# A change to a kernel

A Trainium2 kernel in Tile for eight cores. Each change is traced through the code before it is run; then its result is given, and at the end why.

## The inputs

From the reference program:

~~~python
D_MODEL = 1024
BATCH = 1
SEQ = 1024
DEPTH = 1
HEAD_DIM = 64
BLOCK_Q = 128
N_SB_HEADS = 4
DIL_PATTERNS = ((128, 1), (512, 4), (2048, 16))
N_DIL_GROUPS = len(DIL_PATTERNS)
N_DIL_HEADS = 4
N_FOX_HEADS = 4
N_DIFF_HEADS = 4
DIFF_QK_DIM = HEAD_DIM // 2
N_BRANCH = 4
BRANCH_WIDTH = 4 * HEAD_DIM
D_FF = 4 * D_MODEL
RMS_EPS = 1e-6
N_ALIBI = N_DIL_GROUPS * N_DIL_HEADS + N_DIFF_HEADS
SB_W = N_SB_HEADS * HEAD_DIM
DIL_W = N_DIL_GROUPS * N_DIL_HEADS * HEAD_DIM
FOX_W = N_FOX_HEADS * HEAD_DIM
DIFF_QK_W = N_DIFF_HEADS * 2 * DIFF_QK_DIM
DIFF_V_W = N_DIFF_HEADS * HEAD_DIM
GATE_W = N_BRANCH * D_MODEL
SPLIT_SIZES = (SB_W,) * 3 + (DIL_W,) * 3 + (FOX_W,) * 3 + (N_FOX_HEADS,) + (DIFF_QK_W, DIFF_QK_W, DIFF_V_W) + (GATE_W,)
D_IN = sum(SPLIT_SIZES)
SPLIT_OFFSETS = tuple(sum(SPLIT_SIZES[:i + 1]) for i in range(len(SPLIT_SIZES) - 1))
kernel_name = 'hybrid_gated_four_mixer_decoder'
_drawn_inputs = setup_float32
def setup_float32(seed: int = 0) -> dict:
    key = jax.random.key(0)
    ks = jax.random.split(key, 16)
    nrm = lambda k, shape, scale: jax.random.normal(k, shape, jnp.float32) * scale
    return {
        'x': nrm(ks[0], (BATCH, SEQ, D_MODEL), 1.0),
        'mix_norm_g': 1.0 + nrm(ks[1], (DEPTH, D_MODEL), 0.05),
        'w_in': nrm(ks[2], (DEPTH, D_MODEL, D_IN), D_MODEL ** -0.5),
        'b_forget': jax.random.uniform(ks[3], (DEPTH, N_FOX_HEADS), jnp.float32, 1.0, 4.0),
        'lambda_q1': nrm(ks[4], (DEPTH, DIFF_QK_DIM), 0.1),
        'lambda_k1': nrm(ks[5], (DEPTH, DIFF_QK_DIM), 0.1),
        'lambda_q2': nrm(ks[6], (DEPTH, DIFF_QK_DIM), 0.1),
        'lambda_k2': nrm(ks[7], (DEPTH, DIFF_QK_DIM), 0.1),
        'diff_norm_g': 1.0 + nrm(ks[8], (DEPTH, HEAD_DIM), 0.05),
        'w_branch': nrm(ks[9], (DEPTH, N_BRANCH, BRANCH_WIDTH, D_MODEL), BRANCH_WIDTH ** -0.5),
        'w_out': nrm(ks[10], (DEPTH, D_MODEL, D_MODEL), D_MODEL ** -0.5),
        'mlp_norm_g': 1.0 + nrm(ks[11], (DEPTH, D_MODEL), 0.05),
        'w_up': nrm(ks[12], (DEPTH, D_MODEL, D_FF), D_MODEL ** -0.5),
        'w_down': nrm(ks[13], (DEPTH, D_FF, D_MODEL), D_FF ** -0.5),
        'final_norm_g': 1.0 + nrm(ks[14], (D_MODEL,), 0.05),
    }
def setup_float32(seed=0):
    import zlib
    import numpy as np
    out = dict(_drawn_inputs(seed))
    spreads = {}
    factors = {'lambda_k1': 3.351, 'lambda_q2': 6.506, 'lambda_k2': 6.227, 'diff_norm_g': 2.957}
    for name, (base, spread) in spreads.items():
        noise = np.random.default_rng([zlib.crc32(name.encode()), seed]).standard_normal(out[name].shape)
        drawn = base * np.exp(spread * noise) if base else spread * noise
        out[name] = __import__('jax').numpy.asarray(drawn.astype(out[name].dtype))
    for name, factor in factors.items():
        out[name] = (out[name] * factor).astype(out[name].dtype)
    return out
def setup_inputs():
    return {k: jnp.asarray(v).astype(jnp.bfloat16) for k, v in setup_float32(0).items()}
~~~

## The kernel

This version passes the check below. Parts that the changes do not touch are left out, as marked.

~~~python
import numpy as np
import ml_dtypes
from concourse import mybir, bass
from concourse.replica_groups import get_dma_mask_from_physical, logical_to_physical_core_id
from concourse.libnrt import PhysicalAddress
AF = mybir.ActivationFunctionType
AL = mybir.AluOpType
AX = mybir.AxisListType
BF = mybir.dt.bfloat16
# ... lines 10 to 17 stand in the diff
def _masks():
    out = np.zeros((2, 128, len(MASKS), 128), np.float32)
    a = np.arange(128)
    row, col = a[:, None], a[None, :]
    for r in range(2):
        def put(n, v):
# ... lines 24 to 52 stand in the diff
        put("MONE", -np.ones((128, 128)))
    return _bf(out.reshape(2, 128, -1))
def _pieces(v):
    v = np.asarray(v, np.float64)
    hi = v.astype(ml_dtypes.bfloat16).astype(np.float64)
    mid = (v - hi).astype(ml_dtypes.bfloat16).astype(np.float64)
    lo = (v - hi - mid).astype(ml_dtypes.bfloat16).astype(np.float64)
    return [hi, mid, lo]
def _augs():
    q = np.zeros((8, 7, 6, 512))
    k = np.zeros((8, 7, 8, 512))
    i = np.arange(512)
    cls1 = np.concatenate([c + 2 * np.arange(256) for c in range(2)])
    cls2 = np.concatenate([c + 8 * np.arange(64) for c in range(8)])
# ... lines 67 to 91 left out
def kernel(tc, ins, outs):
    nc = tc.nc
    pe, act, dve, pool, sp = nc.tensor, nc.scalar, nc.vector, nc.gpsimd, nc.sync
    ET = mybir.EngineType
    GROUP = [list(range(8))]
    c_mask = nc.inline_tensor(_masks(), name="c_mask")
    c_id = nc.inline_tensor(_bf(np.eye(128)), name="c_id")
# ... lines 99 to 102 left out
    c_ab = nc.inline_tensor(np.array([[[-1.0, 0.0]], [[0.0, -1.0]]], np.float32), name="c_ab")
    w_in = ins["w_in"][0].rearrange("(k p) c -> p k c", p=128)
    DS = 32 ** -0.5
    with tc.sbuf_pool(name="cst", bufs=1) as cp, tc.sbuf_pool(name="main", bufs=1) as mp, \
            tc.psum_pool(name="ps", bufs=1) as pp:
        def bank(shape, dt=F32, name="T", tag="T"):
            return pp.tile(shape, dt, name=name, tag=tag, bufs={"T": 3, "O": 1, "gp": 2, "S": 2}[tag])
        def mt(shape, dt, name, off, bufs=1, tag=None):
            return mp.tile(shape, dt, name=name, tag=tag or name, bufs=bufs, offset=int(off * KB))
        xt = mt([128, 4, 1024], BF, "xt", 0)
        idt = cp.tile([128, 128], BF, name="idt")
        ident = idt[:]
# ... lines 115 to 121 stand in the diff
        act.dma_start(out=idt[:], in_=c_id[:, :])
        xv = ins["x"][0].rearrange("(j i r) d -> r j i d", r=2, i=128)
        for j in range(4):
            sp.dma_start(out=xt[:, j, :], in_=xv[bass.ds(pr, 1), j].rearrange("o i d -> (o i) d"))
        def wcol(dst, base):
            sp.dma_start(out=dst, in_=w_in[:, :, bass.ds(ph * 64 + base, 64)])
        for s, base in enumerate((512, 2304, 3584, 4356)):
            wcol(WV[:, :, s * 64:(s + 1) * 64], base)
        sp.dma_start(out=WV[:, :, 256:257], in_=w_in[:, :, bass.ds(ph + 3840, 1)])
        bases = (0, 3072, 256, 3328, 768, 3844, 1536, 4100, 1024, 1280, 1792, 2048, 2560, 2816)
        for s in (2, 3, 6, 7, 0, 1, 4, 5, 8, 9, 10, 11, 12, 13):
            wcol(W[:, :, s, :], bases[s])
        bfg = cp.tile([128, 1], BF, name="bfg")
        sp.dma_start(out=bfg[:], in_=ins["b_forget"][0:1, bass.ds(ph, 1)].broadcast_to([128, 1]))
        fc = cp.tile([128, 132], F32, name="fc")
        sp.dma_start(out=fc[:], in_=c_f[:, :])
# ... lines 138 to 146 stand in the diff
        sp.dma_start(out=KA[64:71].rearrange("p s c -> p (s c)"),
                     in_=c_ak[bass.ds(pid, 1)].rearrange("o p f -> (o p) f"))
        mk = cp.tile([128, len(MASKS), 128], BF, name="mk")
        def M(n, w=1):
            return mk[:, MI[n]:MI[n] + w, :].rearrange("p m c -> p (m c)")
        lamv = cp.tile([128, 4, 32], BF, name="lamv")
        for n, nm_ in enumerate(("lambda_q1", "lambda_k1", "lambda_q2", "lambda_k2")):
            sp.dma_start(out=lamv[:, n, :], in_=ins[nm_][0:1, :].broadcast_to([128, 32]))
        dg = cp.tile([128, 64], BF, name="dg")
        sp.dma_start(out=dg[:], in_=ins["diff_norm_g"][0:1, :].broadcast_to([128, 64]))
        g2T = cp.tile([128, 8], BF, name="g2T")
        sp.dma_start(out=g2T[:], in_=ins["mlp_norm_g"][0].rearrange("(k p) -> p k", p=128))
        xl = cp.tile([128, 1024], BF, name="xl")
        xlv = ins["x"][0].rearrange("(c i r) d -> c r i d", r=2, i=64)
        for p in range(2):
            sp.dma_start(out=xl[p * 64:(p + 1) * 64, :],
                         in_=xlv[bass.ds(pid, 1), p].rearrange("o i d -> (o i) d"))
        ar = act.partition_id()
# ... lines 165 to 168 left out
        def spin(n):
            for m in range(n):
                pe.matmul(bank([128, 512], name="spin", tag=("O", "gp")[m % 2])[:], lhsT=zero[:, 0:128], rhs=zero[:], start=True, stop=True)
# ... lines 172 to 182 left out
        hT = mt([128, 8, 512], BF, "hT", 34.25)
# ... lines 184 to 194 left out
        def scale(t):
# ... lines 196 to 236 left out
        def zstep(S):
            j0 = S % 4
# ... lines 239 to 246 left out
        act.activation(KA[0:64, 0, :], ps[64:128, :], AF.Copy)
        ps = proj(3, "S")
        dve.tensor_copy(KA[0:64, 2, :], ps[0:64, :])
        dve.tensor_copy(KA[0:64, 1, :], ps[64:128, :])
        moves = [(KA[0:64, 3:6, :], KA[0:64, 0:3, :]), (SBK[:, 1, :], SBK[:, 0, :]),
                 (Vt[:, 4:8], Vt[:, 0:4]), (fl[:, 4:8], fl[:, 0:4])]
        with tc.collective(replica_groups=GROUP, shared_outs=[m[0] for m in moves], sems=1, stream="pair") as cc:
            for arm in tc.SwitchCoreId([ET.Pool], n=512):
                peer = logical_to_physical_core_id(arm.logical ^ 1, arm.node_id_4)
                pa = PhysicalAddress.from_phys(peer, node_id=arm.node_id_4)
                mask = get_dma_mask_from_physical(int(arm) % 128, peer)
                for dst, src in moves:
                    cc.remote_dma(dst, src, remote_sem=cc.sems[0], pid=pa.pnc, routing_id=pa.rid, dma_engine_mask=mask)
            cc.wait_inc(cc.sems[0], 16 * len(moves), acquire=[m[0] for m in moves])
        ps = proj(0)
        act.activation(SBQ[:], ps[0:64, :], AF.Copy, scale=0.125)
# ... lines 263 to 269 stand in the diff
        dve.tensor_scalar(QA[32:64, 2, :], ps[96:128, :], DS, None, AL.mult)
        zstep(0)
        zstep(1)
        ps = proj(4)
        dve.tensor_scalar(QA[0:64, 4, :].rearrange("p (c m) -> p c m", c=2), perm(ps[0:64, :], 2), 0.125, None, AL.mult)
        dve.tensor_scalar(QA[0:64, 5, :].rearrange("p (c m) -> p c m", c=8), perm(ps[64:128, :], 8), 0.125, None, AL.mult)
# ... lines 276 to 278 left out
        pool.tensor_scalar(nbf[:], bfg[:], -1.0, None, AL.mult)
        fsp = cp.tile([128, 8], F32, name="fsp")
        act.activation(fsp[:], fl[:], AF.Softplus, scale=-1.0, bias=nbf[:])
        ps = proj(5)
        dve.tensor_copy(KA[0:64, 6, :].rearrange("p (c m) -> p c m", c=2), perm(ps[0:64, :], 2))
        dve.tensor_copy(KA[0:64, 7, :].rearrange("p (c m) -> p c m", c=8), perm(ps[64:128, :], 8))
# ... lines 285 to 318 left out
        wbr = mt([128, 2, 4, 1024], BF, "wbr", 142.75)
# ... lines 320 to 324 left out
        sp.dma_start(out=wo[:], in_=ins["w_out"][0].rearrange("(k p) d -> p k d", p=128))
        g3 = cp.tile([128, 1024], BF, name="g3")
        sp.dma_start(out=g3[:], in_=ins["final_norm_g"].rearrange("(o d) -> o d", o=1).broadcast_to([128, 1024]))
        wupv = ins["w_up"][0].rearrange("(k p) (f c) -> f p k c", p=128, c=512)
        wdnv = ins["w_down"][0].rearrange("(f q p) d -> f p q d", p=128, q=4)
        wup, wdn = [None] * 8, [None] * 8
        for f, off in ((5, 158.75), (6, 166.75), (0, 0), (1, 8), (2, 16), (3, 24), (4, 58.25)):
# ... lines 332 to 335 left out
        for j in range(1, 4):
            w = 512 - 128 * j
            pool.tensor_tensor(sp2[:, off2[j]:off2[j] + w], spt[:, j, 0:w], spt[:, 4 + j, 0:w], AL.add)
        lp = cp.tile([128, 2, 32], F32, name="lp")
        pool.tensor_tensor(lp[:], lamv[:, 0:4:2, :], lamv[:, 1:4:2, :], AL.mult)
        ls = cp.tile([128, 2], F32, name="ls")
        dve.tensor_reduce(ls[:], lp[:], AX.X, AL.add)
        le = cp.tile([128, 2], F32, name="le")
        act.activation(le[:], ls[:], AF.Exp)
        nlam = cp.tile([128, 1], F32, name="nlam")
        pool.tensor_tensor(nlam[:], le[:, 1:2], le[:, 0:1], AL.subtract)
        pool.tensor_scalar(nlam[:], nlam[:], -0.2, None, AL.add)
        dg8 = cp.tile([128, 64], F32, name="dg8")
        pool.tensor_scalar(dg8[:], dg[:], 0.8, None, AL.mult)
        nm = cp.tile([128, 6, 4], BF, name="nm")
        nmp = cp.tile([128, 3, 2, 2], BF, name="nmp")
# ... lines 352 to 358 stand in the diff
                pe.matmul(mr[0:1, j * 128:(j + 1) * 128], lhsT=nm[:, slot, j:j + 1], rhs=ident, start=True, stop=True)
            return mr
# ... lines 361 to 384 stand in the diff
        def smax_dil():
            for j in range(4):
                S = bank([128, 512], name="S", tag="S")
                f0 = 0 if j else 64
                view = S[:, 0:384].rearrange("p (o c) -> p o c", o=2)[:, :, f0:192]
                keys = KA[0:71, 2:6:3, :][:, :, max(0, 128 * j - 64):128 * j + 128]
# ... lines 391 to 410 stand in the diff
            act.activation(mrow[:], m0[0:1, :], AF.Copy)
            m1 = maxrow(4)
            dve.tensor_tensor(mrow[:].rearrange("o (m c) -> o m c", c=2), mrow[:].rearrange("o (m c) -> o m c", c=2),
                              m1[0:1, :].rearrange("o (c m) -> o m c", c=2), AL.min)
            m2 = maxrow(5)
            dve.tensor_tensor(mrow[:].rearrange("o (m c) -> o m c", c=8), mrow[:].rearrange("o (m c) -> o m c", c=8),
                              m2[0:1, :].rearrange("o (c m) -> o m c", c=8), AL.min)
            dve.tensor_copy(QA[64:65, 3, :], mrow[:])
            act.activation(QA[64:65, 4, :].rearrange("o (c m) -> o c m", c=2), perm(mrow[:], 2), AF.Copy)
            dve.tensor_copy(QA[64:65, 5, :].rearrange("o (c m) -> o c m", c=8), perm(mrow[:], 8))
        def newP():
            return mt([128, 512], BF, "PT", 97.75, bufs=5)
        def pv_dense(O, P, S, mix, n):
            j0 = S % 4
# ... lines 425 to 459 stand in the diff
                    pe.matmul(T[:, 0:w], lhsT=M(tri), rhs=spt[:, 4 * o2 + j0, 0:w], start=False, stop=j0 == 3 and o2 == 1)
                for j2 in range(j0 + 1, 4):
                    w2 = 512 - 128 * j2
                    pe.matmul(T[:, (j2 - j0) * 128:w], lhsT=M("MONE"), rhs=sp2[:, off2[j2]:off2[j2] + w2],
# ... lines 464 to 497 stand in the diff
                if s < 8:
                    j0 = s % 4
                    w = 192 if j0 < 3 else 128
                    pe.matmul(D[0:65, j0 * 128:j0 * 128 + w], lhsT=Vt[:, s, 1, 0:65], rhs=P[:, 0:w],
                              start=s == 0, stop=False, skip_group_check=True)
                    return
                b = s - 8
                c, mb = b // 2, b % 2
                w = 256 if mb == 0 else 128
                od1 = D[0:65, :].rearrange("v (m c) -> v c m", c=2)
                od2 = D[0:65, :].rearrange("v (m c) -> v c m", c=8)
                pe.matmul(od1[:, c, mb * 128:mb * 128 + w], lhsT=V12[:, 0, b, 0:65], rhs=P[:, 0:w],
# ... lines 510 to 518 stand in the diff
                    if k == 7:
                        act.activation(G[:, :, d, :], gp[:].rearrange("p (s i) -> p s i", s=8), AF.Tanh, scale=0.5)
                    if k % 2 == 1:
# ... lines 522 to 576 stand in the diff
            pool.tensor_tensor(dss[:], dss[:], mhalf[:, 0:4], AL.pow)
            yield
# ... lines 579 to 671 stand in the diff
        st = cp.tile([128, 8], F32, name="st")
        scr = mt([128, 1024], BF, "scr", 100.75)
        def resid(half):
            c = slice(half * 512, half * 512 + 512)
# ... lines 676 to 700 stand in the diff
            act.activation(scr[:, c], x1[:, c], AF.Square, accum_out=st[:, half:half + 1])
        dve.tensor_tensor(st[:, 2:3], st[:, 0:1], st[:, 1:2], AL.add)
        dve.tensor_scalar(st[:, 2:3], st[:, 2:3], 1.0 / 1024, 1e-6, AL.mult, AL.add)
# ... lines 704 to 718 stand in the diff
        for n, c in enumerate((slice(0, 512), slice(512, 768), slice(768, 1024))):
            for f in range(8):
                for q in range(4):
                    pe.matmul(dn[n][:], lhsT=aT[:, f, q, :], rhs=wdn[f][:, q, c],
                              start=f == 0 and q == 0, stop=f == 7 and q == 3)
            dve.scalar_tensor_tensor(x1[:, c], dn[n][:], st[:, 3:4], x1[:, c], AL.mult, AL.add)
            act.activation(scr[:, c], x1[:, c], AF.Square, accum_out=st[:, 4 + n:5 + n])
            dve.tensor_tensor(x1[:, c], x1[:, c], g3[:, c], AL.mult)
        dve.tensor_reduce(st[:, 7:8], st[:, 4:7], AX.X, AL.add)
        dve.tensor_scalar(st[:, 7:8], st[:, 7:8], 1.0 / 1024, 1e-6, AL.mult, AL.add)
        pool.tensor_tensor(st[:, 7:8], st[:, 7:8], mhalf[:, 0:1], AL.pow)
        parts = [slice(c * 256, c * 256 + 256) for c in range(4)]
        for n, c in enumerate(parts):
            if n % 2 == 0:
                dve.tensor_scalar(of[:, c], x1[:, c], st[:, 7:8], None, AL.mult)
# ... lines 734 to 737 left out
        with tc.collective(replica_groups=GROUP, shared_outs=[og[:]], sems=4) as cc:
            for arm in tc.SwitchCoreId([ET.Pool], n=512):
# ... lines 740 to 742 left out
                mask = get_dma_mask_from_physical(int(arm) % 128, root)
                for n, c in enumerate(parts):
                    cc.remote_dma(og[:, rank, c], of[:, c], remote_sem=cc.sems[n], pid=pa.pnc, routing_id=pa.rid,
                                  dma_engine_mask=mask)
                if rank == 0:
# ... lines 748 to 751 left out
                    for n, c in enumerate(parts):
                        cc.wait_inc(cc.sems[n], total, acquire=[og[:, :, c]])
# ... lines 754 to 758 left out
~~~

## The check

Each version is built for the chip and then run in the instruction-level simulator with its race detector on. The run must end, and the outputs must be finite and agree with the reference within bounds. A version can fail by a data race, a semaphore race, a deadlock, NaN or inf, wrong values, a read of memory that it has not written, or a refusal by the build. The simulator fills memory that was never written with NaN and refuses most reads of bytes that still belong to an earlier tile. Tile gives a tile its slot at its first write; tiles of one tag take their slots in the order in which the code first writes them, while other ready work may be reordered; a deadlock over slots is found when the kernel is built. The race detector takes semaphore waits and drains, with what follows from them, as order. Queue order serves between TensorE's matmuls and transposes, except in the row-tile case below; on another engine it does not order a compute instruction's write after an earlier compute instruction's read, whatever the distance. It also counts as data races, when nothing orders them, two engines on one PSUM bank and 32-partition quadrant, reads included; two matmuls from different row tiles of one tiling mode into one bank and quadrant; and two Pool instructions in which different Q7 cores both read or both write the same 16 partitions, the cores being counted from each operand's start partition. A wait on an engine's compute instruction covers its earlier compute instructions. Most reads of SBUF or PSUM bytes last written under another tensor's name are refused, padding included.

## Change 1, to the kernel above

~~~diff
--- before.py
+++ after.py
@@ -10,8 +10,9 @@
 F32 = mybir.dt.float32
 NEG = -1.0e30
 KB = 1024
-MASKS = ["SC0", "SC1", "TC0", "TC1", "ST0", "ST1", "SN0", "SN1", "D0S", "D0S_", "D0S__", "D0T", "D0T_", "D0T__",
-         "D1Sp", "D1Sd", "D1Td", "D1Tp", "D2S", "D2T", "UGE", "UOX", "UXO", "MONE"]
+MASKS = ["Z0", "Z1", "Z2", "SC0", "Z3", "Z4", "Z5", "SC1", "TC0", "TC1", "ST0", "ST1", "SN0", "SN1",
+         "D0S", "D0S_", "D0S__", "D0T", "D0T_", "D0T__", "D1Sp", "D1Sd", "D1Td", "D1Tp", "D2T", "D2S",
+         "UGE", "UOX", "UXO", "MONE"]
 MI = {n: i for i, n in enumerate(MASKS)}
 def _bf(a):
     return np.asarray(a, dtype=np.float32).astype(ml_dtypes.bfloat16)
@@ -24,29 +25,31 @@
             out[r, :, MI[n], :] = v
         def neg(ok):
             return np.where(ok, 0.0, NEG)
+        def cap(ok):
+            return np.where(ok, -NEG, 0.0)
         d0s, d0t = [], []
         for o in range(2):
             kr = r if o == 0 else 1 - r
             dS = 2 * (row - col) + r - kr
             dT = -2 * (row - col) + r - kr
             put(f"SC{o}", neg(dS >= 0))
-            put(f"TC{o}", neg(dT >= 0))
+            put(f"TC{o}", cap(dT >= 0))
             put(f"ST{o}", (dT > 0).astype(np.float32))
-            put(f"SN{o}", neg(dT > 0))
+            put(f"SN{o}", cap(dT > 0))
             kk = np.arange(-64, 128)[None, :]
             dd = 2 * (row - kk) + r - kr
             d0s.append(neg((dd >= 0) & (dd <= 128)))
             qq = np.arange(0, 192)[None, :]
             dd = 2 * (qq - row) + r - kr
-            d0t.append(neg((dd >= 0) & (dd <= 128)))
+            d0t.append(cap((dd >= 0) & (dd <= 128)))
         out[r, :, MI["D0S"]:MI["D0S"] + 3, :] = np.concatenate(d0s, 1).reshape(128, 3, 128)
         out[r, :, MI["D0T"]:MI["D0T"] + 3, :] = np.concatenate(d0t, 1).reshape(128, 3, 128)
         put("D1Sd", neg(row >= col))
         put("D1Sp", neg(col >= row))
-        put("D1Td", neg(col >= row))
-        put("D1Tp", neg(row >= col))
+        put("D1Td", cap(col >= row))
+        put("D1Tp", cap(row >= col))
         put("D2S", neg((row // 64 == col // 64) & (row >= col)))
-        put("D2T", neg((row // 64 == col // 64) & (col >= row)))
+        put("D2T", cap((row // 64 == col // 64) & (col >= row)))
         put("UGE", -(row >= col).astype(np.float32))
         put("UXO", -(2 * row + 1 - r >= 2 * col + r).astype(np.float32))
         put("UOX", -(2 * row + r >= 2 * col + 1 - r).astype(np.float32))
@@ -115,7 +118,8 @@
         gT = cp.tile([128, 8], BF, name="gT")
         W = mt([128, 8, 14, 64], BF, "W", 16)
         WV = mt([128, 8, 257], BF, "WV", 30)
-        WG = mt([128, 8, 1024], BF, "WG", 42.25)
+        WG = mt([128, 8, 768], BF, "WG", 42.25)
+        WG2 = mt([128, 8, 256], BF, "WG2", 54.25)
         pid = sp.partition_id()
         pr, ph = pid % 2, pid // 2
         act.dma_start(out=gT[:], in_=ins["mix_norm_g"][0].rearrange("(k p) -> p k", p=128))
@@ -138,9 +142,9 @@
         identf, upper = fc[:, 0:128], fc[0:4, 128:132]
         ab = cp.tile([4, 2], F32, name="ab")
         sp.dma_start(out=ab[:], in_=c_ab[bass.ds(pr, 1)].rearrange("a o c -> (a o) c").broadcast_to([4, 2]))
-        QA = mt([128, 6, 512], BF, "QA", 66.25)
-        SBQ = mt([64, 512], BF, "SBQ", 72.25)
-        KA = mt([128, 8, 512], BF, "KA", 73.25)
+        QA = mt([128, 6, 512], BF, "QA", 74.25)
+        SBQ = mt([64, 512], BF, "SBQ", 80.25)
+        KA = mt([128, 8, 512], BF, "KA", 66.25)
         SBK = mt([64, 2, 512], BF, "SBK", 81.25)
         sp.dma_start(out=QA[64:71].rearrange("p s c -> p (s c)"),
                      in_=c_aq[bass.ds(pid, 1)].rearrange("o p f -> (o p) f"))
@@ -263,7 +267,8 @@
         dve.tensor_scalar(QA[0:64, 0, :], ps[64:128, :], 0.125, None, AL.mult)
         act.dma_start(out=mk[:].rearrange("p m c -> p (m c)"),
                       in_=c_mask[bass.ds(ar % 2, 1)].rearrange("o p f -> (o p) f"))
-        act.dma_start(out=WG[:], in_=w_in[:, :, bass.ds((ar // 2) * 1024 + 4612, 1024)])
+        act.dma_start(out=WG[:], in_=w_in[:, :, bass.ds((ar // 2) * 1024 + 4612, 768)])
+        act.dma_start(out=WG2[:], in_=w_in[:, :, bass.ds((ar // 2) * 1024 + 5380, 256)])
         ps = proj(2)
         dve.tensor_scalar(QA[0:64, 3, :], ps[0:64, :], 0.125, None, AL.mult)
         dve.tensor_scalar(QA[0:32, 1, :], ps[64:96, :], DS, None, AL.mult)
@@ -352,7 +357,16 @@
         mrow = cp.tile([1, 512], F32, name="mrow")
         Y = mt([128, 4, 4, 64], BF, "Y", 118.75)
         rec = cp.tile([128, 4, 4], F32, name="rec")
-        G = mt([128, 8, 8, 64], BF, "G", 102.75)
+        G = mt([128, 8, 6, 64], BF, "G", 102.75)
+        junk = cp.tile([128, 512], BF, name="junk")
+        tm = cp.tile([128, 4], F32, name="tm")
+        MZ = M("Z0", 8).rearrange("p (o c) -> p o c", o=2)
+        def masked_max(out, scores, mask, init=3.0e38):
+            n = [int(v) for v in scores.shape[1:]]
+            jk = junk[:, 0:int(np.prod(n))]
+            if len(n) == 2:
+                jk = jk.rearrange("p (a b) -> p a b", a=n[0])
+            dve.tensor_tensor_reduce(jk, scores, mask, -1.0, init, AL.add, AL.min, out)
         def maxrow(slot):
             mr = bank([1, 512], name="mr")
             for j in range(4):
@@ -361,24 +375,24 @@
         def smax_dense(slot, ks):
             for j in range(4):
                 w = (j + 1) * 128
+                m = MZ[:, :, 512 - w:512]
                 S = None
                 for o in range(2):
                     if S is None or j >= 2:
                         S, c = bank([128, 512], name="S", tag="S"), 0
                     k0 = (ks + 3 * o) * 512
                     pe.matmul(S[:, c:c + w], lhsT=QA[0:71, slot, j * 128:(j + 1) * 128], rhs=KF[0:71, k0:k0 + w],
-                              start=c == 0, stop=False, skip_group_check=True)
+                              start=c == 0, stop=o == 1 or j >= 2, skip_group_check=True)
                     c += w
-                    pe.matmul(S[:, c - 128:c], lhsT=ident, rhs=M(f"SC{o}"), start=False, stop=o == 1 or j >= 2,
-                              skip_group_check=True)
-                    if j >= 2:
-                        dve.tensor_reduce(nmp[:, slot, j - 2, o:o + 1], S[:, 0:c], AX.X, AL.max, negate=True)
-                    elif o == 1:
-                        dve.tensor_reduce(nm[:, slot, j:j + 1], S[:, 0:c], AX.X, AL.max, negate=True)
+                    if j < 2:
+                        if o == 1:
+                            masked_max(nm[:, slot, j:j + 1], S[:, 0:c].rearrange("p (o c) -> p o c", o=2), m)
+                    elif o == 0:
+                        masked_max(tm[:, j:j + 1], S[:, 0:w], m[:, 0])
                     else:
-                        continue
-                    yield
-            dve.tensor_tensor(nm[:, slot, 2:4], nmp[:, slot, :, 0], nmp[:, slot, :, 1], AL.min)
+                        masked_max(nm[:, slot, j:j + 1], S[:, 0:w], m[:, 1], tm[:, j:j + 1])
+                    if j >= 2 or o == 1:
+                        yield
         def setmax(slot):
             mr = maxrow(slot)
             act.activation(QA[64:65, slot, :], mr[0:1, :], AF.Copy)
@@ -391,20 +405,17 @@
                 mask = M("D0S", 3).rearrange("p (o c) -> p o c", o=2)[:, :, f0:192]
                 pe.matmul(view, lhsT=QA[0:71, 3, j * 128:(j + 1) * 128], rhs=keys, start=True, stop=False,
                           skip_group_check=True)
-                pe.matmul(view, lhsT=ident, rhs=mask, start=False, stop=False, skip_group_check=True)
                 pe.matmul(S[:, 384:512], lhsT=QA[0:71, 5, j * 128:(j + 1) * 128],
-                          rhs=KA[0:71, 7, j * 128:(j + 1) * 128], start=False, stop=False, skip_group_check=True)
-                pe.matmul(S[:, 384:512], lhsT=ident, rhs=M("D2S"), start=False, stop=True, skip_group_check=True)
-                dve.tensor_reduce(nm[:, 3, j:j + 1], view, AX.XY, AL.max, negate=True)
-                dve.tensor_reduce(nm[:, 5, j:j + 1], S[:, 384:512], AX.X, AL.max, negate=True)
+                          rhs=KA[0:71, 7, j * 128:(j + 1) * 128], start=False, stop=True, skip_group_check=True)
+                masked_max(nm[:, 3, j:j + 1], view, mask)
+                masked_max(nm[:, 5, j:j + 1], S[:, 384:512], M("D2S"))
                 yield
                 c, b = j // 2, j % 2
                 w = (b + 1) * 128
                 S = bank([128, 512], name="S", tag="S")
                 pe.matmul(S[:, 0:w], lhsT=QA[0:71, 4, j * 128:(j + 1) * 128],
-                          rhs=KA[0:71, 6, c * 256:c * 256 + w], start=True, stop=False)
-                pe.matmul(S[:, 0:w], lhsT=ident, rhs=M("D1Sp", 2)[:, 256 - w:256], start=False, stop=True)
-                dve.tensor_reduce(nm[:, 4, j:j + 1], S[:, 0:w], AX.X, AL.max, negate=True)
+                          rhs=KA[0:71, 6, c * 256:c * 256 + w], start=True, stop=True)
+                masked_max(nm[:, 4, j:j + 1], S[:, 0:w], M("D1Sp", 2)[:, 256 - w:256])
                 yield
         def setmax_dil():
             m0 = maxrow(3)
@@ -425,35 +436,36 @@
             for j in range(j0, 4):
                 pe.matmul(O[:, j, 0:n], lhsT=P[:, (j - j0) * 128:(j - j0 + 1) * 128], rhs=Vt[:, S, mix, 0:n],
                           start=S == 0 and j == j0, stop=False, skip_group_check=True)
-        def pipelined(n, score, value):
-            pend = []
+        pend = []
+        def drain(n):
+            while len(pend) > n:
+                pend.pop(0)()
+        def pipelined(n, score, value, done=None):
             for S in range(n):
-                pend.append(score(S))
-                if S >= 2:
-                    value(S - 2, pend[S - 2])
+                P = score(S)
+                pend.append(lambda S=S, P=P: value(S, P))
+                if S == n - 1 and done is not None:
+                    pend.append(done)
+                drain(3)
                 yield
-            value(n - 2, pend[n - 2])
-            value(n - 1, pend[n - 1])
-            yield
-        def attn_dense(slot, ks, mix, O):
+        def attn_dense(slot, ks, mix, O, done):
             def score(S):
                 j0 = S % 4
                 w = 512 - 128 * j0
                 T = bank([128, 512])
                 pe.matmul(T[:, 0:w], lhsT=KA[0:71, ks + 3 * (S // 4), j0 * 128:(j0 + 1) * 128],
-                          rhs=QA[0:71, slot, j0 * 128:512], start=True, stop=False)
-                pe.matmul(T[:, 0:128], lhsT=ident, rhs=M(f"TC{S // 4}"), start=False, stop=True)
+                          rhs=QA[0:71, slot, j0 * 128:512], start=True, stop=True)
                 P = newP()
                 act.activation(P[:, 0:w], T[:, 0:w], AF.Exp)
+                dve.tensor_tensor(P[:, 0:128], P[:, 0:128], M(f"TC{S // 4}"), AL.min)
                 return P
-            return pipelined(8, score, lambda S, P: pv_dense(O(), P, S, mix, 65))
-        def attn_sb(O):
+            return pipelined(8, score, lambda S, P: pv_dense(O(), P, S, mix, 65), done)
+        def attn_sb(O, done):
             def score(S):
                 j0 = S % 4
                 w = 512 - 128 * j0
                 T = bank([128, 512])
                 pe.matmul(T[:, 0:w], lhsT=SBKf[:, S * 128:(S + 1) * 128], rhs=SBQ[:, j0 * 128:512], start=True, stop=False)
-                pe.matmul(T[:, 0:128], lhsT=ident, rhs=M(f"SN{S // 4}"), start=False, stop=False)
                 o = S // 4
                 for o2 in range(2):
                     tri = "UGE" if o2 == o else "UXO" if o == 0 else "UOX"
@@ -464,34 +476,34 @@
                               start=False, stop=j2 == 3)
                 P = newP()
                 act.activation(P[:, 0:w], T[:, 0:w], AF.Exp)
+                dve.tensor_tensor(P[:, 0:128], P[:, 0:128], M(f"SN{S // 4}"), AL.min)
                 return P
-            return pipelined(8, score, lambda S, P: pv_dense(O(), P, S, 0, 64))
-        def attn_dil(OD):
+            return pipelined(8, score, lambda S, P: pv_dense(O(), P, S, 0, 64), done)
+        def attn_dil(OD, done):
             def score0(S):
                 j0, o = S % 4, S // 4
                 w = 192 if j0 < 3 else 128
                 T = bank([128, 512])
                 pe.matmul(T[:, 0:w], lhsT=KA[0:71, 2 + 3 * o, j0 * 128:(j0 + 1) * 128],
-                          rhs=QA[0:71, 3, j0 * 128:j0 * 128 + w], start=True, stop=False)
-                pe.matmul(T[:, 0:w], lhsT=ident, rhs=M("D0T", 3)[:, o * 192:o * 192 + w], start=False, stop=True)
+                          rhs=QA[0:71, 3, j0 * 128:j0 * 128 + w], start=True, stop=True)
                 P = newP()
                 act.activation(P[:, 0:w], T[:, 0:w], AF.Exp)
+                dve.tensor_tensor(P[:, 0:w], P[:, 0:w], M("D0T", 3)[:, o * 192:o * 192 + w], AL.min)
                 return P
             def score1(b):
                 w = 256 if b % 2 == 0 else 128
                 T = bank([128, 512])
                 pe.matmul(T[:, 0:w], lhsT=KA[0:71, 6, b * 128:(b + 1) * 128], rhs=QA[0:71, 4, b * 128:b * 128 + w],
                           start=True, stop=False, skip_group_check=True)
-                pe.matmul(T[:, 0:w], lhsT=ident, rhs=M("D1Td", 2)[:, 0:w], start=False, stop=False, skip_group_check=True)
                 pe.matmul(T[:, 256:384], lhsT=KA[0:71, 7, b * 128:(b + 1) * 128], rhs=QA[0:71, 5, b * 128:(b + 1) * 128],
-                          start=False, stop=False, skip_group_check=True)
-                pe.matmul(T[:, 256:384], lhsT=ident, rhs=M("D2T"), start=False, stop=True, skip_group_check=True)
+                          start=False, stop=True, skip_group_check=True)
                 P = newP()
-                if w == 256:
-                    act.activation(P[:, 0:384], T[:, 0:384], AF.Exp)
-                else:
-                    act.activation(P[:, 0:128], T[:, 0:128], AF.Exp)
-                    act.activation(P[:, 256:384], T[:, 256:384], AF.Exp)
+                dst, src, cap = P[:, 0:384], T[:, 0:384], M("D1Td", 3)
+                if w == 128:
+                    dst, src = (v[:, 0:512].rearrange("p (a c) -> p a c", a=2)[:, :, 0:128] for v in (P, T))
+                    cap = mk[:, MI["D1Td"]:MI["D1Td"] + 3:2, :]
+                act.activation(dst, src, AF.Exp)
+                dve.tensor_tensor(dst, dst, cap, AL.min)
                 return P
             def value(s, P):
                 D = OD()
@@ -510,9 +522,9 @@
                           start=False, stop=False, skip_group_check=True)
                 pe.matmul(od2[:, 2 * b:2 * b + 2, :], lhsT=V12[:, 1, b, 0:65], rhs=P[:, 256:384],
                           start=False, stop=b == 3, skip_group_check=True)
-            return pipelined(12, lambda s: score0(s) if s < 8 else score1(s - 8), value)
+            return pipelined(12, lambda s: score0(s) if s < 8 else score1(s - 8), value, done)
         def gates():
-            for d in range(8):
+            for d in range(6):
                 gp = bank([128, 512], name="gate", tag="gp")
                 for k in range(8):
                     pe.matmul(gp[:], lhsT=WG[:, k, d * 128:(d + 1) * 128], rhs=hT[:, k, :], start=k == 0, stop=k == 7)
@@ -522,55 +534,60 @@
                         yield
         gate = gates()
         class Lazy:
-            def __init__(self, shape, name):
-                self.a, self.t = (shape, name), None
+            def __init__(self, shape, name, tag="O"):
+                self.a, self.t = (shape, name, tag), None
             def __call__(self):
                 if self.t is None:
-                    self.t = bank(self.a[0], name=self.a[1], tag="O")
+                    self.t = bank(self.a[0], name=self.a[1], tag=self.a[2])
                 return self.t
-        def run(main, side=None, every=1, fill=1):
+        def fill(n):
+            for _ in range(n):
+                next(gate, None)
+        def run(main, sides, fills):
             for n, _ in enumerate(main):
-                if side is not None:
+                fill(int(fills[n]))
+                for side in sides:
                     next(side, None)
-                if n % every == 0:
-                    for _ in range(fill):
-                        next(gate, None)
-            if side is not None:
+            for side in sides:
                 for _ in side:
                     pass
         def bc(ap):
             return ap.unsqueeze(2).broadcast_to([128, 4, 64])
-        run(smax_dense(1, 1), fill=2)
+        def smax_then_set(slot, ks):
+            yield from smax_dense(slot, ks)
+            setmax(slot)
+            yield
+        run(smax_dense(1, 1), [], "112211")
         vtp = bank([128, 4, 128], BF, name="vtp")
         for b in range(4):
             pe.transpose(vtp[:, b, :], VT[:, b * 128:(b + 1) * 128], ident)
         setmax(1)
         dve.tensor_copy(V12[:, 0, :, 0:64], vtp[:, :, 0:64])
         dve.tensor_copy(V12[:, 1, :, 0:64], vtp[:, :, 64:128])
-        next(gate, None)
-        next(gate, None)
-        O1 = Lazy([128, 4, 66], "O1")
-        run(attn_dense(1, 1, 3, O1), smax_dense(2, 1), every=4)
+        fill(1)
         df = cp.tile([128, 4, 64], F32, name="df")
-        setmax(2)
-        dve.reciprocal(rec[:, 0, :], O1()[:, :, 64])
-        dve.tensor_tensor(df[:], O1()[:, :, 0:64], bc(rec[:, 0, :]), AL.mult)
-        next(gate, None)
-        O2 = Lazy([128, 4, 66], "O2")
-        run(attn_dense(2, 1, 3, O2), smax_dense(0, 0), every=4)
-        setmax(0)
         df2 = cp.tile([128, 4, 64], F32, name="df2")
         dss = cp.tile([128, 4], F32, name="dss")
-        next(gate, None)
-        next(gate, None)
-        def diff_tail():
+        O1 = Lazy([128, 4, 66], "O1")
+        O2 = Lazy([128, 4, 66], "O2")
+        OF = Lazy([128, 4, 66], "OF")
+        OD = Lazy([66, 512], "OD", "gp")
+        OS = Lazy([128, 4, 66], "OS")
+        def done1():
+            dve.reciprocal(rec[:, 0, :], O1()[:, :, 64])
+            dve.tensor_tensor(df[:], O1()[:, :, 0:64], bc(rec[:, 0, :]), AL.mult)
+        def done2():
             dve.reciprocal(rec[:, 1, :], O2()[:, :, 64])
             dve.tensor_scalar(rec[:, 1, :], rec[:, 1, :], nlam[:], None, AL.mult)
             dve.tensor_tensor(df2[:], O2()[:, :, 0:64], bc(rec[:, 1, :]), AL.mult)
+        def diff_tail():
+            yield
+            yield
+            yield
             yield
             dve.tensor_tensor(df[:], df[:], df2[:], AL.add)
             yield
-            dve.tensor_tensor(df2[:], df[:], df[:], AL.mult)
+            pool.tensor_tensor(df2[:], df[:], df[:], AL.mult)
             yield
             dve.tensor_reduce(dss[:], df2[:], AX.X, AL.add)
             dve.tensor_scalar(dss[:], dss[:], 1.0 / 64, 1e-6, AL.mult, AL.add)
@@ -579,93 +596,112 @@
             dve.tensor_tensor(df[:], df[:], bc(dss[:]), AL.mult)
             yield
             dve.tensor_tensor(Y[:, :, 3, :], df[:], dg8[:].unsqueeze(1).broadcast_to([128, 4, 64]), AL.mult)
-            yield
-        OF = Lazy([128, 4, 66], "OF")
-        dtail = diff_tail()
-        side = smax_dil()
-        for n, _ in enumerate(attn_dense(0, 0, 2, OF)):
-            next(dtail, None)
-            next(side, None)
-            if n % 2 == 0:
-                next(gate, None)
-        for _ in side:
-            pass
-        setmax_dil()
-        dve.reciprocal(rec[:, 3, :], OF()[:, :, 64])
-        dve.tensor_tensor(Y[:, :, 2, :], OF()[:, :, 0:64], bc(rec[:, 3, :]), AL.mult)
-        for _ in range(4):
-            next(gate, None)
-        OD = Lazy([66, 512], "OD")
-        run(attn_dil(OD), every=2)
+        def donef():
+            dve.reciprocal(rec[:, 3, :], OF()[:, :, 64])
+            dve.tensor_tensor(Y[:, :, 2, :], OF()[:, :, 0:64], bc(rec[:, 3, :]), AL.mult)
         odS = mt([65, 512], F32, "odS", 120.75)
-        dve.tensor_copy(odS[:], OD()[0:65, :])
-        for _ in gate:
-            pass
-        GR = mt([128, 8, 8, 64], BF, "GR", 110.75)
+        def doned():
+            dve.tensor_copy(odS[:], OD()[0:65, :])
+        run(attn_dense(1, 1, 3, O1, done1), [smax_then_set(2, 1)], "01010110")
+        fill(1)
+        run(attn_dense(2, 1, 3, O2, done2), [smax_then_set(0, 0)], "01010110")
+        fill(1)
+        run(attn_dense(0, 0, 2, OF, donef), [smax_dil(), diff_tail()], "10101001")
+        fill(24)
+        GR = mt([128, 8, 6, 64], BF, "GR", 110.75)
         with tc.collective(replica_groups=GROUP, shared_outs=[GR[:]], sems=1) as cc:
             inc = cc.remote_dma_broadcast_einops(GR[:], G[:], remote_sem=cc.sems[0], rearrange="R p S d i -> S p R d i")
             cc.wait_inc(cc.sems[0], inc, acquire=[GR[:]])
+        for f, off in ((0, 42.25), (1, 66.25)):
+            wdn[f] = mt([128, 4, 1024], BF, f"wdn{f}", off)
         yp = [bank([128, 512], BF, name="yp", tag="S") for t in range(2)]
-        ysT = mt([128, 8, 2, 64], BF, "ysT", 34.25)
+        ysT = mt([128, 8, 2, 64], BF, "ysT", 122.75)
         def ytrans(t):
             for j in range(4):
                 pe.transpose(yp[t][:, j * 128:(j + 1) * 128], Y[:, j, 2 * t:2 * t + 2, :].rearrange("p u c -> p (u c)"), ident)
             dve.tensor_copy(ysT[:, :, t, :], yp[t][:].rearrange("p (s i) -> p s i", s=8))
-        OS = Lazy([128, 4, 66], "OS")
-        for n, _ in enumerate(attn_sb(OS)):
-            if n == 1:
-                ytrans(1)
-            if n == 3:
-                ot = bank([128, 4, 66], name="ot", tag="gp")
-                for j in range(4):
-                    pe.transpose(ot[:, j, 0:65], odS[:, j * 128:(j + 1) * 128], identf[0:65, 0:65])
-                dve.reciprocal(rec[:, 2, :], ot[:, :, 64])
-                dve.tensor_tensor(Y[:, :, 1, :], ot[:, :, 0:64], bc(rec[:, 2, :]), AL.mult)
+        sb, dil = attn_sb(OS, None), attn_dil(OD, doned)
+        next(sb)
+        setmax_dil()
+        for c in "sddsddsdddsdddsdds":
+            next(sb if c == "s" else dil)
+        for f in range(2):
+            sp.dma_start(out=wdn[f][:], in_=wdnv[f])
+        ytrans(1)
+        next(sb)
+        ot = bank([128, 4, 66], name="ot", tag="gp")
+        for j in range(4):
+            pe.transpose(ot[:, j, 0:65], odS[:, j * 128:(j + 1) * 128], identf[0:65, 0:65])
+        dve.reciprocal(rec[:, 2, :], ot[:, :, 64])
+        dve.tensor_tensor(Y[:, :, 1, :], ot[:, :, 0:64], bc(rec[:, 2, :]), AL.mult)
+        drain(0)
         dve.tensor_copy(Y[:, :, 0, :], OS()[:, :, 0:64])
         ytrans(0)
         yr = mt([128, 2, 8, 64], BF, "yr", 124.75)
         with tc.collective(replica_groups=GROUP, shared_outs=[yr[:]], sems=1) as cc:
             inc = cc.remote_dma_broadcast_einops(yr[:], ysT[:], remote_sem=cc.sems[0], rearrange="R p S t i -> S p t R i")
             cc.wait_inc(cc.sems[0], inc, acquire=[yr[:]])
+        G2 = mt([128, 8, 2, 64], BF, "G2", 88.75)
+        GR2 = mt([128, 8, 2, 64], BF, "GR2", 116.75)
+        for d in range(2):
+            gp = bank([128, 512], name="gate", tag="gp")
+            for k in range(8):
+                pe.matmul(gp[:], lhsT=WG2[:, k, d * 128:(d + 1) * 128], rhs=hT[:, k, :], start=k == 0, stop=k == 7)
+            act.activation(G2[:, :, d, :], gp[:].rearrange("p (s i) -> p s i", s=8), AF.Tanh, scale=0.5)
+        with tc.collective(replica_groups=GROUP, shared_outs=[GR2[:]], sems=1) as cc:
+            inc = cc.remote_dma_broadcast_einops(GR2[:], G2[:], remote_sem=cc.sems[0], rearrange="R p S d i -> S p R d i")
+            cc.wait_inc(cc.sems[0], inc, acquire=[GR2[:]])
         wup[7] = mt([128, 8, 512], BF, "wup7", 34.25)
-        sp.dma_start(out=wup[7][:], in_=wupv[7])
-        for f, off in enumerate((88.75, 42.25, 50.25, 66.25, 74.25, 142.75, 150.75, 126.75)):
+        for f, off in ((2, 88.75), (3, 50.25), (4, 74.25), (5, 142.75), (6, 150.75), (7, 126.75)):
             wdn[f] = mt([128, 4, 1024], BF, f"wdn{f}", off)
             sp.dma_start(out=wdn[f][:], in_=wdnv[f])
-        spin(12)
+            if f == 2:
+                sp.dma_start(out=wup[7][:], in_=wupv[7])
         mT = [bank([128, 4, 128], name="mT", tag="S") for _ in range(2)]
-        xo = [bank([128, 512], name="xo", tag="gp") for _ in range(2)]
         mS = mt([128, 8, 128], BF, "mS", 122.75)
-        def fold(n, half, gb):
+        def branch(t, d0, nd, outs_):
+            for d in range(nd):
+                for h in range(4):
+                    for u in range(2):
+                        c = (d0 + d) * 128
+                        o, first = outs_[u]
+                        pe.matmul(o[:, :, d, :], lhsT=wbr[u * 64:(u + 1) * 64, t, h, c:c + 128],
+                                  rhs=yr[u * 64:(u + 1) * 64, t, 2 * h:2 * h + 2, :],
+                                  start=first and h == 0 and d == 0, stop=h == 3, skip_group_check=True)
+        def gating(gate_, o, nd):
+            gb = mt([128, 2, nd * 64], BF, f"gb{nd}", 96.75 if nd == 4 else 100.75, bufs=4)
+            dve.scalar_tensor_tensor(gb[:], gate_.rearrange("p r d i -> p r (d i)"), 1.0,
+                                     o.rearrange("p r d i -> p r (d i)"), AL.add, AL.mult)
+            return gb
+        def fold(n, d0, nd, gb, first):
+            half, dd = d0 // 4, d0 % 4
             for r in range(2):
-                pe.matmul(mT[half][:, :, r * 64:(r + 1) * 64], lhsT=ident, rhs=gb[:, r],
-                          start=n == 0 and r == 0, stop=n == 3, skip_group_check=True)
+                pe.matmul(mT[half][:, dd:dd + nd, r * 64:(r + 1) * 64], lhsT=ident, rhs=gb[:, r],
+                          start=first and r == 0, stop=n == 3, skip_group_check=True)
             if n == 3:
-                act.activation(mS[:, half * 4:half * 4 + 4, :], mT[half][:], AF.Copy, scale=0.5)
+                act.activation(mS[:, d0:d0 + nd, :], mT[half][:, dd:dd + nd, :], AF.Copy, scale=0.5)
+        bA = [bank([128, 2, 4, 64], name="bp", tag="O" if n == 3 else "T") for n in range(4)]
+        bB = [bank([128, 2, 2, 2, 64], name="bq", tag="gp") for u in range(2)]
+        branch(0, 0, 4, [(bA[0], True), (bA[1], True)])
+        gA = [gating(GR[:, 2 * n:2 * n + 2, 0:4, :], bA[n][:], 4) for n in range(2)]
+        branch(1, 0, 4, [(bA[2], True), (bA[3], True)])
+        gA += [gating(GR[:, 2 * n:2 * n + 2, 0:4, :], bA[n][:], 4) for n in range(2, 4)]
+        for t in range(2):
+            branch(t, 4, 2, [(bB[u][:, t], t == 0) for u in range(2)])
+        bC = [bank([128, 2, 2, 2, 64], name="bq", tag="T") for u in range(2)]
+        for t in range(2):
+            branch(t, 6, 2, [(bC[u][:, t], t == 0) for u in range(2)])
+        gB = [gating(GR[:, 2 * n:2 * n + 2, 4:6, :], bB[n % 2][:, n // 2], 2) for n in range(4)]
+        for n in range(4):
+            fold(n, 0, 4, gA[n], n == 0)
+        for n in range(4):
+            fold(n, 4, 2, gB[n], n == 0)
+        gC = [gating(GR2[:, 2 * n:2 * n + 2, :, :], bC[n % 2][:, n // 2], 2) for n in range(4)]
+        xo = [bank([128, 512], name="xo", tag=tg) for tg in ("T", "O")]
         def wout(half, ks):
             for k in ks:
                 pe.matmul(xo[half][:], lhsT=mS[:, k, :], rhs=wo[:, k, half * 512:(half + 1) * 512],
                           start=k == 0, stop=k == 7)
-        gbs = []
-        for half in range(2):
-            for t in range(2):
-                bp = [bank([128, 2, 4, 64], name="bp", tag="T" if u == 0 or t == 0 else "O") for u in range(2)]
-                for d in range(4):
-                    for h in range(4):
-                        for u in range(2):
-                            c = (half * 4 + d) * 128
-                            pe.matmul(bp[u][:, :, d, :], lhsT=wbr[u * 64:(u + 1) * 64, t, h, c:c + 128],
-                                      rhs=yr[u * 64:(u + 1) * 64, t, 2 * h:2 * h + 2, :],
-                                      start=h == 0 and d == 0, stop=h == 3, skip_group_check=True)
-                for g in gbs:
-                    fold(*g)
-                gbs = []
-                for u in range(2):
-                    n = 2 * t + u
-                    gb = mt([128, 2, 256], BF, "gb", 96.75, bufs=2)
-                    dve.scalar_tensor_tensor(gb[:], GR[:, 2 * n:2 * n + 2, half * 4:half * 4 + 4, :].rearrange("p r d i -> p r (d i)"),
-                                             1.0, bp[u][:].rearrange("p r d i -> p r (d i)"), AL.add, AL.mult)
-                    gbs.append((n, half, gb))
         x1b = mt([128, 1024], BF, "x1b", 118.75)
         x1 = mt([128, 1024], F32, "x1", 110.75)
         h2T = mt([128, 8, 128], BF, "h2T", 120.75)
@@ -676,25 +712,37 @@
             dve.tensor_tensor(x1b[:, c], xo[half][:], xl[:, c], AL.add)
         hps = {}
         def flip(half):
-            hps[half] = hp = bank([128, 4, 128], BF, name="hp")
+            hps[half] = hp = bank([128, 4, 128], BF, name="hp", tag="gp")
             for k in range(4):
                 pe.transpose(hp[:, k, :], x1b[:, (half * 4 + k) * 128:(half * 4 + k + 1) * 128], ident)
         def h2(half):
             k4 = slice(half * 4, half * 4 + 4)
             dve.tensor_tensor(h2T[:, k4, :], hps[half][:], g2T[:, k4].unsqueeze(2).broadcast_to([128, 4, 128]), AL.mult)
+        ups = {}
+        def up(f, ks):
+            if f not in ups:
+                ups[f] = bank([128, 4, 128], name="ups")
+            for q in range(4):
+                for k in ks:
+                    pe.matmul(ups[f][:, q, :], lhsT=wup[f][:, k, q * 128:(q + 1) * 128], rhs=h2T[:, k, :],
+                              start=k == 0 and q == 0, stop=k == 7 and q == 3, skip_group_check=True)
         wout(0, range(4))
-        for g in gbs:
-            fold(*g)
-        wout(1, range(4))
-        wout(0, range(4, 8))
+        wout(1, range(2))
+        for n in range(4):
+            fold(n, 6, 2, gC[n], False)
+        wout(0, range(4, 6))
+        wout(1, range(2, 4))
+        wout(0, range(6, 8))
         resid(0)
         wout(1, range(4, 7))
         flip(0)
         wout(1, range(7, 8))
         h2(0)
         resid(1)
+        up(0, range(4))
         flip(1)
         h2(1)
+        up(1, range(4))
         for half in range(2):
             c = slice(half * 512, half * 512 + 512)
             dve.tensor_tensor(x1[:, c], xo[half][:], xl[:, c], AL.add)
@@ -704,15 +752,9 @@
         dve.reciprocal(st[:, 3:4], st[:, 2:3])
         aT = mt([128, 8, 4, 128], BF, "aT", 102.75)
         for f in range(8):
-            ups = bank([128, 4, 128], name="ups")
-            order = [(q, k) for q in range(4) for k in range(8)]
-            if f == 0:
-                order = [(q, k) for g in range(2) for q in range(4) for k in range(4 * g, 4 * g + 4)]
-            for n, (q, k) in enumerate(order):
-                pe.matmul(ups[:, q, :], lhsT=wup[f][:, k, q * 128:(q + 1) * 128], rhs=h2T[:, k, :],
-                          start=n == 0, stop=n == 31, skip_group_check=True)
+            up(f, range(4, 8) if f < 2 else range(8))
             rl = mt([128, 4, 128], BF, "rl", 98.75, bufs=2)
-            act.activation(rl[:], ups[:], AF.Relu)
+            act.activation(rl[:], ups[f][:], AF.Relu)
             dve.tensor_tensor(aT[:, f], rl[:], rl[:], AL.mult)
         dn = [bank([128, 512], name="dn", tag="gp"), bank([128, 256], name="dn", tag="gp"), bank([128, 256], name="dn", tag="O")]
         of = mt([128, 1024], BF, "of", 118.75, tag="x1b")
~~~

### Trace

1. The diff, in order.
 - MASKS grows from 24 to 30 names, with zero masks Z0..Z5 in front of SC0 and SC1, and D2T moved ahead of D2S.
 - `cap` gives +1e30 or 0 for TC, SN, D0T, D1Td, D1Tp, D2T.
 - WG is split into WG (768 columns, 42.25) and WG2 (256, 54.25). QA, SBQ and KA move to 74.25, 80.25 and 66.25.
 - G shrinks to 6 columns of blocks. `junk`, `tm` and `masked_max` are added.
 - smax_dense and smax_dil drop the mask matmuls and use `masked_max`.
 - A shared list `pend`, `drain` and a new `pipelined` with `done` replace the old pipeline. Masks in the attentions become a `min` after Exp.
 - OD goes to tag gp. The heads run through `run(main, sides, fills)`, and stick-breaking and dilated attention are interleaved by a string.
 - GR, G2 and GR2 become two gate exchanges. ysT moves to 122.75 and the wdn offsets change.
 - The tail has bA, bB, bC, gA, gB, gC, folds of 4 or 2 blocks, and `up` split over k.

2. Masks. Is every multi-mask view still contiguous? `M("Z0", 8)` is 1024 columns, split into two of 512, each ending in SC0 or SC1. For j=0, `MZ[:, :, 384:512]` is just SC; for j=3 it is 384 zeros and SC. `M("D1Td", 3)` is D1Td, D1Tp, D2T, which matches P columns 0:256 and 256:384. The step-2 slice gives D1Td and D2T for columns 0:128 and 256:384. D1Sp and D1Sd are still adjacent. Closed by the order of the list.

3. `masked_max`. For j=1, w=256 and S[:, 0:512] becomes [128,2,256]; the second matmul has start=False, but the first one's start cleared the bank's bits, so it overwrites, as the Trainium skill's PSUM page states. For j=3, `tm[:, 3:4]` is written at o=0 and read as init at o=1. Scores come from PSUM and the mask from SBUF, so only one tensor input is PSUM. Added, negated and reduced by min, this gives minus the masked maximum. The printed lines do not show the argument order that the builder takes; it reads consistently.

4. Exp without mask. Can a masked entry overflow to inf? It may, since a key in the future can have a large positive bias. `AL.min` with a cap of 0 turns inf into 0, and a valid entry stays below 1e30. Scores in PSUM are finite, so no NaN arises there.

5. SBUF offsets. KA 66.25 + 8 = 74.25, QA + 6 = 80.25, SBQ + 1 = 81.25, then SBK: no overlap. WG 12 KiB ends at 54.25, WG2 4 KiB at 58.25, where wup4 begins. G 6 KiB ends at 108.75, and GR at 110.75 ends at 116.75, where GR2 begins, ending at 118.75. wdn0 at 42.25 covers WG, whose last read is in the gates; 6 blocks of 4 yields are 24, and `fill(24)` exhausts them. wdn1 covers KA, and its DMA comes after all twelve dilated scores. The four gb4 slots end at 100.75 and the four gb2 slots at 102.75. The occupants of 122.75 before ysT are in left-out lines, as is the total of the constants pool.

6. The first pipelines. Take attn_dense(1). At S=7 the list gets value(7) and done1, and `drain(3)` leaves [value 6, value 7, done1]. The next pipeline's S=0, 1, 2 pop these three, and value2(0), the first write of O2, pops at S=3, after done1 has read O1. So the one O bank passes in order. smax_then_set yields 7 times within 8 trips, so QA row 64 of slot 2 is written before attn 2 starts. After attn 0 the list is [v6, v7, donef]; donef pops early in the next phase, before `ytrans(1)` reads Y slot 2. This lag of three entries is the thing to carry forward.

7. The interleaved phase. `next(sb)` is S=0. The string "sddsddsdddsdddsdds" has 6 s and 12 d (2+2+3+3+2). So dil reaches S=11 at the second-to-last character, and sb reaches S=6 at the last.
 - 12th d: the list holds three, say [a, b, c]. Its value vd11 and then `doned` are appended, making five. `drain(3)` pops a and b, leaving [c, vd11, doned].
 - Last s: vs6 is appended, c pops, leaving [vd11, doned, vs6].

8. After the string. `ytrans(1)` does not touch the list. `next(sb)` is S=7: vs7 is appended with no done entry, the list is four long, and one entry pops, vd11. Left: [doned, vs6, vs7].
 Has `doned` then run when odS is read? The next lines are `ot = bank(...)` and `pe.transpose(ot[:, j, 0:65], odS[:, j * 128:(j + 1) * 128], identf[0:65, 0:65])`, for j=0..3. The only writer of odS in the printed lines is `dve.tensor_copy(odS[:], OD()[0:65, :])` inside `doned`. That runs in `drain(0)`, which stands after the transposes and after `dve.tensor_tensor(Y[:, :, 1, :], ...)`.
 So in program order the four transposes read odS, which nothing has written. The copy comes afterwards.

9. Could another line close this? `drain` is called only in `pipelined` and at `drain(0)`. No second write of odS stands in the diff, and the tile is named at `odS = mt([65, 512], F32, "odS", 120.75)`, inside the changed code. The dependency tracking follows program order, so it would order the copy after the read, not before. The bytes 120.75 to 122.75 thus hold no data of odS: fresh memory, or an earlier tile's. The old version copied odS straight after `run(attn_dil(OD), every=2)`, well ahead of the transposes.

10. Remaining places. bC takes the T slots of bA[0] and bA[1] after gA has read them. The gp slots go OD, ot, two WG2 gates, then bB; OD's read in `drain(0)` precedes the WG2 gates. xo's T and O banks come after gA has read bA[2] and bA[3]. mS is written in blocks 0:4, 4:6 and 6:8, and `wout(0, range(4, 6))` and `range(6, 8)` follow the folds that write them. These show no further fault.

11. Weighing. The overflow in step 4 is closed by `min`, and the space in step 5 cannot be formed. The read of odS before its sole write holds on every schedule, since the emission order fixes it. The forecast is a refused read of memory that was not written under odS. A refusal by the build of a tile without a first write is the less likely form.

Verdict before the run: it reads memory that it has not written, or goes out of bounds (chance of passing: 4 in 100).

### Result

The version produced NaN or inf.

~~~text
concourse.bass_interp.WorkerFailure: Worker process crashed during simulation: 1 (exit code 1), 2 (exit code 1), 3 (exit code 1), 4 (exit code 1), 5 (exit code 1), 6 (exit code 1)
Worker 1 raised bass_rust.NonfiniteError: dt.float32@T_3008_set:[[512, 128], [1, 192]]_acted has 2075 nonfinite elements, 8.443196614583332%
(The other workers' errors are in this exception's `raised`, and on stderr.)
~~~

## Trying a fix

Worker 1 reports 2075 nonfinite values in a float32 result of 128 by 192, which is 8.443 per cent of 24576. Width 192 with Exp is `score0` in `attn_dil`; only worker 1's text is printed. The change removed the `D0T` matmul, so `act.activation(P[:, 0:w], T[:, 0:w], AF.Exp)` sees future keys, likely with large positive bias. A corner triangle of side 64 has 2080 cells, so the count fits distant future pairs. Step 4 let the later `min` absorb inf, but the activation has already produced it. The bound must act before Exp: the same `min`, on `T`, with 1e30 or -1e30. Dense, stick-breaking and `score1` share the slip. Separately, step 8's late `doned` needs `drain(2)` before `ot`, leaving `vs6` and `vs7` pending.

~~~diff
--- before.py
+++ after.py
@@ -27,5 +27,5 @@
             return np.where(ok, 0.0, NEG)
         def cap(ok):
-            return np.where(ok, -NEG, 0.0)
+            return np.where(ok, -NEG, NEG)
         d0s, d0t = [], []
         for o in range(2):
@@ -457,6 +457,6 @@
                           rhs=QA[0:71, slot, j0 * 128:512], start=True, stop=True)
                 P = newP()
+                dve.tensor_tensor(T[:, 0:128], T[:, 0:128], M(f"TC{S // 4}"), AL.min)
                 act.activation(P[:, 0:w], T[:, 0:w], AF.Exp)
-                dve.tensor_tensor(P[:, 0:128], P[:, 0:128], M(f"TC{S // 4}"), AL.min)
                 return P
             return pipelined(8, score, lambda S, P: pv_dense(O(), P, S, mix, 65), done)
@@ -476,6 +476,6 @@
                               start=False, stop=j2 == 3)
                 P = newP()
+                dve.tensor_tensor(T[:, 0:128], T[:, 0:128], M(f"SN{S // 4}"), AL.min)
                 act.activation(P[:, 0:w], T[:, 0:w], AF.Exp)
-                dve.tensor_tensor(P[:, 0:128], P[:, 0:128], M(f"SN{S // 4}"), AL.min)
                 return P
             return pipelined(8, score, lambda S, P: pv_dense(O(), P, S, 0, 64), done)
@@ -488,6 +488,6 @@
                           rhs=QA[0:71, 3, j0 * 128:j0 * 128 + w], start=True, stop=True)
                 P = newP()
+                dve.tensor_tensor(T[:, 0:w], T[:, 0:w], M("D0T", 3)[:, o * 192:o * 192 + w], AL.min)
                 act.activation(P[:, 0:w], T[:, 0:w], AF.Exp)
-                dve.tensor_tensor(P[:, 0:w], P[:, 0:w], M("D0T", 3)[:, o * 192:o * 192 + w], AL.min)
                 return P
             def score1(b):
@@ -503,6 +503,6 @@
                     dst, src = (v[:, 0:512].rearrange("p (a c) -> p a c", a=2)[:, :, 0:128] for v in (P, T))
                     cap = mk[:, MI["D1Td"]:MI["D1Td"] + 3:2, :]
+                dve.tensor_tensor(src, src, cap, AL.min)
                 act.activation(dst, src, AF.Exp)
-                dve.tensor_tensor(dst, dst, cap, AL.min)
                 return P
             def value(s, P):
@@ -630,4 +630,5 @@
         ytrans(1)
         next(sb)
+        drain(2)
         ot = bank([128, 4, 66], name="ot", tag="gp")
         for j in range(4):
~~~

Masked scores become -1e30 and Exp gives 0; valid ones pass unchanged. The `min` has one PSUM input, an SBUF mask and a float32 PSUM output, and touches only written columns. No instruction or byte is added for it. `drain(2)` runs only `doned`, so `odS` is written before the transposes, while `OD` and `ot` fit the two gp banks. The remaining risk is a later fault in the gate exchanges or the tail, which this stop may have hidden. Chance of passing: 77 in 100.

The patched version passed the check.

The pass bears out that Exp of unmasked scores, whose result was nonfinite, stopped the first run; the patched version was not run on a chip. The patch cures the fault, since Exp now sees bounded scores. It gives up masking after Exp: each `min` now stands between the matmuls and Exp on the same `T` bank, though the mask matmuls stay gone. No run tested `drain(2)` or the dense, stick-breaking and `score1` hunks alone. That distant future pairs carry a large positive bias is a guess at left-out lines.

## Why change 1 failed

The rule, from the check and the message, is that an inf in an activation's result already fails, even where the next instruction would remove it. `QA` row 64 subtracts the maximum over allowed keys only, so nothing in the printed lines bounds a masked score. Before the change, the mask matmul added -1e30 to those scores ahead of Exp.

On a chip only the checker objects to this inf, as far as the printed code shows: the following `min` caps masked entries at 0 before `pv` reads them. This was not run.

The trace in hindsight. The forecast missed: it named a read of unwritten memory, while the run stopped on inf. Step 4 met the real cause but judged only the value after `min`, and step 11's "The overflow in step 4 is closed by `min`" is false. Step 4's large bias rested on left-out lines.

Steps 7 and 8 recount correctly. The failing run stopped on inf and its printed message neither confirms nor refutes their finding, and the patched version has `drain(2)` before `ot`, which pops `doned`. No run shows how the check would have reported that read.

To carry over. When a mask moves from before an Exp to a clamp after it, check whether the masked scores can exceed the subtracted maximum enough to overflow, since this check refuses an inf in an activation's result even if the next instruction removes it.
